# A change to a kernel

A Trainium2 kernel in raw Bass. Each change is traced through the code before it is run; then its result is given, and at the end why.

## The inputs

From the reference program:

~~~python
D_MODEL = 2048
BATCH = 1
SEQ = 256
DEPTH = 1
DEC_BATCH = 1
DEC_SEQ = 32
PAST_LEN = 128
CHUNK = 64
HEAD_DIM = 64
H_A = 12
KV_A = 4
H_IDX = 8
D_IDX = 64
TOPK_MAX = 256
H_B = 10
KV_B = 2
WINDOW = 128
B_PREV = WINDOW // CHUNK
H_C = 10
C_PREV = 8
C_REACH = C_PREV * CHUNK
C_MAX_REL = 256
D_MIX = (H_A + H_B + H_C) * HEAD_DIM
D_FF = 5504
N_BUCKETS = 32
T5_MAX_DIST = 1024
EPS = 1e-6
NEG = -1e30
ATTN_SCALE = HEAD_DIM ** -0.5
IDX_SCALE = (H_IDX * D_IDX) ** -0.5
SPLIT_WIDTHS = (H_A * HEAD_DIM, KV_A * HEAD_DIM, KV_A * HEAD_DIM, H_IDX * D_IDX, D_IDX, H_IDX,
                H_B * HEAD_DIM, KV_B * HEAD_DIM, KV_B * HEAD_DIM,
                H_C * HEAD_DIM, H_C * HEAD_DIM, H_C * HEAD_DIM)
D_IN = sum(SPLIT_WIDTHS)
kernel_name = 'hybrid_streaming_encoder_step'
_drawn_inputs = setup_inputs
def setup_inputs(seed: int = 0) -> dict:
    key = jax.random.key(seed)
    ks = jax.random.split(key, 20)
    nrm = lambda k, shape, s: jax.random.normal(k, shape, jnp.float32) * s
    n_b = min(WINDOW, PAST_LEN)
    n_c = min(C_REACH, PAST_LEN)
    return {
        'x_prompt': nrm(ks[0], (BATCH, SEQ, D_MODEL), 1.0),
        'x_sample': nrm(ks[1], (DEC_BATCH, DEC_SEQ, D_MODEL), 1.0),
        'cache_a_k': nrm(ks[2], (DEPTH, DEC_BATCH, PAST_LEN, KV_A, HEAD_DIM), 1.0),
        'cache_a_v': nrm(ks[3], (DEPTH, DEC_BATCH, PAST_LEN, KV_A, HEAD_DIM), 1.0),
        'cache_a_kidx': nrm(ks[4], (DEPTH, DEC_BATCH, PAST_LEN, D_IDX), 1.0),
        'cache_b_k': nrm(ks[5], (DEPTH, DEC_BATCH, n_b, KV_B, HEAD_DIM), 1.0),
        'cache_b_v': nrm(ks[6], (DEPTH, DEC_BATCH, n_b, KV_B, HEAD_DIM), 1.0),
        'cache_c_k': nrm(ks[7], (DEPTH, DEC_BATCH, n_c, H_C, HEAD_DIM), 1.0),
        'cache_c_v': nrm(ks[8], (DEPTH, DEC_BATCH, n_c, H_C, HEAD_DIM), 1.0),
        'w_in': nrm(ks[9], (DEPTH, D_MODEL, D_IN), D_MODEL ** -0.5),
        'w_out': nrm(ks[10], (DEPTH, D_MIX, D_MODEL), D_MIX ** -0.5),
        'qk_norm': 1.0 + nrm(ks[11], (DEPTH, 6, HEAD_DIM), 0.01),
        'sinks': nrm(ks[12], (DEPTH, H_B), 0.5),
        'c_rel_bias': nrm(ks[13], (DEPTH, 2 * C_MAX_REL + 1, H_C), 0.1),
        't5_rel_bias': nrm(ks[14], (N_BUCKETS, H_A + H_B), 0.1),
        'norm_gains': 1.0 + nrm(ks[15], (DEPTH, 3, D_MODEL), 0.01),
        'w_ffn_gate': nrm(ks[16], (DEPTH, 2, D_MODEL, D_FF), D_MODEL ** -0.5),
        'w_ffn_up': nrm(ks[17], (DEPTH, 2, D_MODEL, D_FF), D_MODEL ** -0.5),
        'w_ffn_down': nrm(ks[18], (DEPTH, 2, D_FF, D_MODEL), D_FF ** -0.5),
    }
def setup_inputs(seed=0):
    import zlib
    import numpy as np
    out = dict(_drawn_inputs(seed))
    spreads = {}
    factors = {'qk_norm': 5.254, 'sinks': 8.0, 'c_rel_bias': 7.729, 't5_rel_bias': 4.903}
    for name, (base, spread) in spreads.items():
        noise = np.random.default_rng([zlib.crc32(name.encode()), seed]).standard_normal(out[name].shape)
        drawn = base * np.exp(spread * noise) if base else spread * noise
        out[name] = __import__('jax').numpy.asarray(drawn.astype(out[name].dtype))
    for name, factor in factors.items():
        out[name] = (out[name] * factor).astype(out[name].dtype)
    return out
~~~

## The kernel

This version passes the check below. Parts that the changes do not touch are left out, as marked.

~~~python
from contextlib import ExitStack
import numpy as np
import concourse.bass as bass
from concourse import mybir
ALU = mybir.AluOpType
ACT = mybir.ActivationFunctionType
AX_X = mybir.AxisListType.X
F32 = mybir.dt.float32
F32R = mybir.dt.float32r
P = 128
HD = 64
CHUNK = 64
# ... lines 13 to 30 left out
class Phase:
    def __init__(self, name, strips, tiles, n0, ld0, **more):
        self.name, self.strips, self.tiles, self.n0, self.ld0 = name, strips, tiles, n0, ld0
        self.more = more
def plan_phases(d_tiles, f_tiles):
    phases, n, ld = [], 0, 0
    thirds = [f_tiles - 2 * (f_tiles // 3), f_tiles // 3, f_tiles // 3]
    def add(name, strips, tiles, **more):
        nonlocal n, ld
        phases.append(Phase(name, strips, tiles, n, 0 if name == "wo" else ld, **more))
        n += strips
        ld += 0 if name == "wo" else strips
    for ffn in range(2):
        f0 = 0
        for t, size in enumerate(thirds):
            add("up", 2 * size, d_tiles, ffn=ffn, f0=f0, size=size, first=t == 0)
# ... lines 47 to 53 left out
    for a, b in zip(phases, phases[1:]):
        a.next = b
    phases[-1].next = None
    return phases
def encoder_step(nc, xp, xs, cak, cav, caki, cbk, cbv, cck, ccv, w_in, w_out, qk_norm, sinks, c_bias, t5_bias,
                 gains, w_gate, w_up, w_down, onehot,
                 yt, pak, pav, paki, pbk, pbv, pck, pcv, sak, sav, saki, sbk, sbv, sck, scv):
    T_P, D = xp.shape[1:]
# ... lines 62 to 65 left out
    NT = T_P + T_S
    DT, FT = D // P, D_FF // P
# ... lines 68 to 71 left out
    phases = plan_phases(DT, FT)
    thirds = [p.more["size"] for p in phases if p.name == "up"][:3]
# ... lines 74 to 81 left out
    o_vb = o_kb + KV_B * HD
    o_qc = o_vb + KV_B * HD
    o_kc = o_qc + H_C * HD
    o_vc = o_kc + H_C * HD
    assert o_vc + H_C * HD == D_IN
    ctx = ExitStack()
    with ctx:
        def sb(name, shape, dt=F32, scope=ctx):
            return scope.enter_context(nc.sbuf_tensor(name, shape, dt))
        def sem(name):
            return ctx.enter_context(nc.semaphore(name))
        xT = sb("xT", [P, DT, NT])
        h_hi = sb("h_hi", [P, DT, NT], F32R)
        h_lo = sb("h_lo", [P, DT, NT], F32R)
        raw = [sb(f"raw{s}", [P, 16, P]) for s in range(2)]
        w_hi = [sb(f"w_hi{s}", [P, 16, P], F32R) for s in range(2)]
        w_lo = [sb(f"w_lo{s}", [P, 16, P], F32R) for s in range(2)]
# ... lines 99 to 104 stand in the diff
        mean_d = sb("mean_d", [P, P])
        mean_hd = sb("mean_hd", [P, P])
        mean_hd2 = sb("mean_hd2", [P, 2])
        eps = sb("eps", [P, 1])
        g_cols = sb("g_cols", [P, 3 * DT])
        qk_cols = sb("qk_cols", [P, 6])
        sink_rows = sb("sink_rows", [P, 2, 5])
        neg_sinks = sb("neg_sinks", [P, 2, 5])
        rstd = sb("rstd", [P, NT])
        sumsq = sb("sumsq", [P, NT])
        sqx = sb("sqx", [P, NT])
        sd_x = sb("sd_x", [P, NT])
        x_ssq = sb("x_ssq", [P, 3])
        x_sd = sb("x_sd", [P, 3])
        x_inv = sb("x_inv", [P, 3])
        warm = gu_hi[:, 0:2, :].rearrange("p k n -> p (k n)")[:, 0:512]
        x_square = gu_lo[:, 0:8, :].rearrange("p k n -> p (k n)")[:, 0:D]
        KEYS = T_P + PAST + T_S
        kt_a = sb("kt_a", [P, 2, KEYS])
        kt_b = sb("kt_b", [P, KEYS])
        kt_i = sb("kt_i", [P, KEYS])
        kc_cache = sb("kc_cache", [P, 5, P])
        v_a = sb("v_a", [P, 4, 2 * P])
        v_b = sb("v_b", [P, 4, P])
        with ExitStack() as scope:
            xrow = sb("xrow", [P, 3, D], F32, scope)
        with ExitStack() as scope:
            g_act = sb("g_act", [P, NT], F32, scope)
            g_sig = sb("g_sig", [P, NT], F32, scope)
            u_act = sb("u_act", [P, NT], F32, scope)
            gu = sb("gu", [P, NT], F32, scope)
            y_t = [sb(f"y_t{s}", [P, NT], F32, scope) for s in range(2)]
        z_prep = sb("z_prep", [P, 10, NT])
        z_q = [sb(f"z_q{s}", [P, NT]) for s in range(2)]
# ... lines 139 to 149 left out
        with ExitStack() as scope:
            gain_rows = sb("gain_rows", [3 * DT, P], F32, scope)
            t5_rows = sb("t5_rows", [T5_BUCKETS, H_A + H_B], F32, scope)
            hot = sb("hot", [T5_BUCKETS, VEC], F32, scope)
# ... lines 154 to 174 left out
        ld = [sem("strip_loaded0"), sem("strip_loaded1")]
# ... lines 176 to 178 left out
        hi_rdy = sem("w_hi_ready")
        lo_rdy = sem("w_lo_ready")
        used = sem("strip_multiplied")
        evac = sem("product_read")
        part_used = sem("wo_strip_half_multiplied")
        x_in = [sem(f"x_loaded{c}") for c in range(4)]
        xs_in = sem("x_sample_loaded")
        gains_in = sem("gains_loaded")
        small_in = sem("small_inputs_loaded")
        cache_in = sem("key_caches_loaded")
        vcache_in = sem("v_cache_loaded")
        pool_built = sem("pool_constants_cleared")
        consts = sem("constants_built")
        start_tr = sem("start_transposed")
# ... lines 193 to 198 stand in the diff
        x_sq = sem("first_x_squares_summed")
        x_sd_rdy = sem("first_x_deviation_ready")
        g_scaled = sem("first_gate_scaled")
        sqx_rdy = sem("x_squares_ready")
        acc_rdy = sem("x_squares_summed")
        hhi_rdy = sem("h_hi_ready")
        hlo_rdy = sem("h_lo_ready")
        rstd_rdy = sem("x_rstd_ready")
        sig_rdy = sem("silu_ready")
        gu_rdy = sem("gated_ready")
        guh_rdy = sem("gated_hi_ready")
        gul_rdy = sem("gated_lo_ready")
        m_done = sem("misc_bank_written")
# ... lines 212 to 244 left out
        y_out = [sem("y_stored0"), sem("y_stored1")]
        y_half = sem("last_y_first_rows_ready")
        pe_passed = sem("narrow_product_begins")
        pool_passed = sem("pool_passed_wait")
        dve_link = sem("vector_step")
        block = ctx.enter_context(nc.Block())
        bank_start = psum[2:7]
        TURNED = 1 + DT
        TOK = [slice(P, 2 * P), slice(0, P), slice(T_P, NT)]
        ROWS = [P, P, T_S]
        NKEY = [T_P, P, PAST + T_S]
        KEY0 = [0, 0, T_P]
        CONSTS = 2
        def strip_no(ph, j, s):
# ... lines 259 to 266 stand in the diff
            if ph.name == "prep" and j * 2 + s == ph.strips - 1:
                return ph.next, 0, 0
            if s == 0:
                return ph, j, 1
            if isinstance(j, int) and j == ph.strips // 2 - 1 and ph.name != "prep":
                return (ph.next, 0, 0) if ph.next else None
            return ph, j + 1, 0
        def bodies(eng, ph, body, peel_first=False, strips=2):
            count = ph.strips // strips
            start = int(peel_first)
            for j in range(start):
                body(j)
            with eng.Fori(start, count - 1) as i:
                body(i)
# ... lines 281 to 323 left out
        phase = {p.name: p for p in phases if p.name not in ("up", "down")}
# ... lines 325 to 349 left out
        def split_no(ph, j, s, half):
            if ph.name == "wo" and isinstance(j, int) and j == 1:
                return strip_no(ph, 1, 0) * 2 + (1 + s + 2 * half)
            return strip_no(ph, j, s) * 2 + (half + 1)
# ... lines 354 to 359 left out
        def wo_tiles(eng, ph, s, col, heads, first, last, landed):
            n = last - first
            if heads is None:
                r = (H_A + H_B) * HD + (first - 11) * P
                eng.dma_start(raw[buf(ph, s)][:, first:last, :],
                              w_out[0][r:r + n * P, col].rearrange("(k p) n -> p k n", p=P)).then_inc(landed, 16)
                return
            for c in range(2):
                r = heads[c] * HD
                eng.dma_start(raw[buf(ph, s)][c * HD:(c + 1) * HD, first:last, :],
                              w_out[0][r:r + n * HD, col].rearrange("(k p) n -> p k n", p=HD)).then_inc(landed, 16)
        def wo_a_heads(eng, ph, s, col, landed):
            for g in range(2):
                wo_tiles(eng, ph, s, col, (6 * g, 6 * g + 3), 3 * g, 3 * g + 3, landed)
        @block.sync
        def _(sp):
            sp.dma_start(xrow[0:T_S, 2, :], xs[0]).then_inc(xs_in, 16)
            def load_x(c):
                cols = slice(c * D // 4, (c + 1) * D // 4)
                sp.dma_start(xrow[:, 0:2, cols], xp[0, :, cols].rearrange("(t p) c -> p t c", p=P)).then_inc(x_in[c], 16)
            def pieces(ph, j, s):
                half = [slice(0, 8), slice(8, ph.tiles)]
                m = ph.more
# ... lines 383 to 394 stand in the diff
                    starts = [o_qi + i * P for i in range(4)] + [o_ki] + [o_ka + i * P for i in range(4)] + [o_kb, o_vb]
                    return [(raw[buf(ph, s)][:, k, :], w[:, k, starts[t]:starts[t] + P]) for k in half]
                raise AssertionError(ph.name)
            def w_in_cols(ph, s, cols):
                w = w_in[0].rearrange("(k p) n -> p k n", p=P)
                r = raw[buf(ph, s)]
                if len(cols) == 1:
                    return [(r[:, k, :], w[:, k, cols[0]]) for k in (slice(0, 8), slice(8, 16))]
# ... lines 403 to 409 stand in the diff
            for ph in phases:
                if ph.name in ("up", "down"):
                    first = 1 if ph.n0 == 0 else 0
                    if first:
                        load_x(0)
                        load_x(1)
                        halves = pieces(ph, 0, 0)
                        load(ph, 0, 0, halves[:1], first_in)
                        load_x(2)
# ... lines 419 to 424 stand in the diff
                        sp.dma_start(hot[:, :], onehot).then_inc(small_in, 16)
                        sp.dma_start(sink_rows[:, :, :].rearrange("p a b -> p (a b)"), bass.AP(sinks.tensor, 0, [[0, P], [1, H_B]])).then_inc(small_in, 16)
                        sp.dma_start(kt_a[:, :, T_P:T_P + PAST], cak.rearrange("(t p) k -> p t k", p=P)).then_inc(cache_in, 16)
                        for c in range(2):
                            sp.dma_start(kt_i[c * HD:(c + 1) * HD, T_P:T_P + PAST], caki).then_inc(cache_in, 16)
                        sp.dma_start(kt_b[:, T_P:T_P + PAST], cbk).then_inc(cache_in, 16)
# ... lines 431 to 437 stand in the diff
                    for t in range(ph.strips):
                        load(ph, t // 2, t % 2)
                elif ph.name == "cb":
                    with sp.Fori(0, 5) as i:
                        load(ph, i * 2, 0, w_in_cols(ph, 0, [bass.ds(i * P + o_kc, P)]))
                        load(ph, i * 2, 1, w_in_cols(ph, 1, [bass.ds(i * P + o_qc, P)]))
                        load(ph, i * 2 + 1, 0, w_in_cols(ph, 0, [bass.ds(i * HD + o_qb, HD), bass.ds(i * HD + (o_qb + 5 * HD), HD)]))
                        load(ph, i * 2 + 1, 1, w_in_cols(ph, 1, [bass.ds(i * P + o_vc, P)]))
                elif ph.name == "a":
                    with sp.Fori(0, 3) as i:
                        for s in range(2):
                            c = o_qa + s * 6 * HD
                            load(ph, i, s, w_in_cols(ph, s, [bass.ds(i * HD + c, HD), bass.ds(i * HD + (c + 3 * HD), HD)]))
                else:
                    def wo_loads(j, ph=ph):
                        for s in range(2):
                            sp.wait_ge(lo_rdy, strip_no(ph, j, s) * 2 - 2)
                            col = bass.ds(j * 2 * P + s * P, P)
                            if isinstance(j, int):
                                wo_a_heads(sp, ph, s, col, ld_wo[s])
                            wo_tiles(sp, ph, s, col, (H_A, H_A + 5), 6, 11, ld_wo[s])
                            wo_tiles(sp, ph, s, col, None, 11, 16, ld_wo[s])
                    wo_loads(0)
                    wo_loads(1)
                    for half in range(2):
                        for s in range(2):
                            sp.wait_ge(lo_rdy, split_no(ph, 1, s, half))
                            col = slice((4 + s) * P, (5 + s) * P)
                            if half == 0:
                                wo_tiles(sp, ph, s, col, (H_A + 2, H_A + 7), 8, 11, ld_half[s])
                                wo_tiles(sp, ph, s, col, None, 11, 16, ld_half[s])
                            else:
                                wo_a_heads(sp, ph, s, col, ld_wo[s])
                                wo_tiles(sp, ph, s, col, (H_A, H_A + 5), 6, 8, ld_wo[s])
                    with sp.Fori(3, ph.strips // 2) as j:
                        wo_loads(j)
            sp.wait_ge(evac, phases[-1].n0 + DT)
            sp.dma_start(yt[(DT - 1) * P:DT * P, P:NT], y_t[1][:, P:NT]).then_inc(y_out[1], 16)
# ... lines 476 to 482 left out
        def _(pe):
            def products(ph, j, s, rhs, ks, n, first_k, last_k, when=None, bank=None):
                for k in ks:
# ... lines 486 to 488 left out
                    b = buf(ph, s)
                    out = (bank or bank_w[b])[:, 0:NT]
                    pe.matmul(out, w_hi[b][:, k, :], hi, start=(k == first_k), stop=False)
                    pe.matmul(out, w_hi[b][:, k, :], lo, start=False, stop=False)
                    mm = pe.matmul(out, w_lo[b][:, k, :], hi, start=False, stop=(k == last_k))
                return mm
            def strip(ph, j, s, rhs, when=None, part=(0, None)):
                n = strip_no(ph, j, s)
# ... lines 497 to 499 left out
                if a < 8:
                    if a == 0:
                        pe.wait_ge(lo_rdy, n * 2 + 1)
                    mm = products(ph, j, s, rhs, range(a, min(b, 8)), n, 0, ph.tiles - 1, when)
                if b > 8:
                    if a <= 8:
                        pe.wait_ge(lo_rdy, n * 2 + 2)
# ... lines 507 to 511 left out
            def gu_rhs(k):
                return gu_hi[:, k, :], gu_lo[:, k, :]
# ... lines 514 to 520 left out
            def x_norm(index):
                pe.wait_ge(acc_rdy, DT * (index + 1))
                misc_begin([0, 1, MISC_END][index])
                if index == 0:
                    for rows, cols in ((P, slice(0, P)), (P, slice(P, T_P)), (T_S, slice(T_P, NT))):
                        mm = pe.matmul(bank_m[:, cols], mean_d[0:rows, :], sumsq[0:rows, cols], start=True, stop=True)
# ... lines 527 to 550 left out
            def scores(U, r, b, q, kt, paired):
# ... lines 552 to 555 left out
                for c in range(2):
                    half = slice(c * HD, (c + 1) * HD)
                    mm = pe.matmul(bank_s[c][0:ROWS[r], b * T_P:b * T_P + NKEY[r]], q[half, TOK[r]],
                                   kt[half, KEY0[r]:KEY0[r] + NKEY[r]], start=True, stop=True)
# ... lines 560 to 636 left out
            def last_bodies():
                order = [11, 12, 13, 14, 15, 8, 9, 10, 6, 7, 0, 3, 1, 4, 2, 5]
                def wo(j, s, first, last):
                    ph, ks = phase["wo"], order[first:last]
                    n, bank = strip_no(ph, j, s), wo_bank(j, s)
                    if first == 0:
                        if isinstance(j, int) and j == 2:
                            pe.wait_ge(evac, strip_no(ph, 0, s) + 1)
# ... lines 645 to 650 left out
                        pe.wait_ge(lo_rdy, split_no(ph, j, s, 0))
                    def when(k):
                        if k == order[8]:
                            pe.wait_ge(lo_rdy, split_no(ph, j, s, 1))
# ... lines 655 to 725 left out
                with pe.Fori(3, phase["wo"].strips // 2) as j:
                    wo(j, 0, 0, 16)
                    wo(j, 1, 0, 16)
            def prep_items(step):
                for it in PREP_ITEMS.get(step, []):
                    if it[0] == "n":
                        head_sum(misc_no[it], norm_no[it])
                    elif it[0] == "v":
                        tile, strips = {"va0": (2, 8), "va1": (3, 9), "vb": (9, 11)}[it[1]]
                        pe.wait_ge(evac, phase["prep"].n0 + strips)
# ... lines 736 to 744 left out
                    elif it[0] == "i":
# ... lines 746 to 750 left out
                        for c in range(2):
                            half = slice(c * HD, (c + 1) * HD)
                            mm = pe.matmul(psum[2 + u % 2 * 2 + c][0:ROWS[r], 0:NKEY[r]],
                                           z_prep[half, 4 + t, TOK[r]], kt_i[half, KEY0[r]:KEY0[r] + NKEY[r]],
# ... lines 755 to 763 left out
            def turn_x(k, plain):
# ... lines 765 to 767 left out
                for t in range(3):
                    src = xrow[:, t, k * P:(k + 1) * P]
# ... lines 770 to 801 left out
            for ph in phases:
                if ph.name == "up":
                    if ph.more["first"]:
# ... lines 805 to 820 left out
                    with pe.Fori(2 if ph.n0 == 0 else 1 if ph.more["first"] else 0, ph.strips // 2) as j:
                        strip(ph, j, 0, h_rhs)
                        strip(ph, j, 1, h_rhs)
                elif ph.name == "down":
# ... lines 825 to 830 left out
                    with pe.Fori(0, ph.strips // 2) as j:
# ... lines 832 to 834 left out
                elif ph.name == "prep":
# ... lines 836 to 838 left out
                    for t in range(2, ph.strips):
# ... lines 840 to 842 left out
                elif ph.name == "cb":
# ... lines 844 to 852 left out
                    with pe.Fori(2, 5) as i:
# ... lines 854 to 865 left out
        def k_place(name):
# ... lines 867 to 871 left out
            rows = slice(t * P, (t + 1) * P)
            return kt_a[:, t, :], pak[rows, :], sak[rows, :], 0
        @block.scalar
        def _(act):
            act.dma_start(gain_rows[:, :], gains[0].rearrange("g (k p) -> (g k) p", p=P)).then_inc(gains_in, 16)
            def split(at, halves=(0, 1)):
                if at is None:
                    return
                ph, j, s = at
                n = strip_no(ph, j, s)
                if 0 in halves:
                    if ph.name == "wo" and isinstance(j, int) and j == 2:
                        act.wait_ge(ld_half[s], 16 * 3)
# ... lines 885 to 891 stand in the diff
                        act.wait_ge(used, n - 1)
                if 1 in halves and ph.name == "wo" and isinstance(j, int) and j in (1, 2):
                    if j == 2:
                        act.wait_ge(ld_wo[s], wo_landed(j))
                    act.wait_ge(used, n - 1)
                for half in halves:
                    k = half_tiles(ph, half)
# ... lines 899 to 905 stand in the diff
                act.activation(sqx[:, :], xT[:, j, :], ACT.Square).then_inc(sqx_rdy, 1)
                h_upper(index, j)
            def h_upper(index, j):
                act.activation(h_hi[:, j, :], xT[:, j, :], ACT.Copy, scale=g_cols[:, bass.ds(j + index * DT, 1)]).then_inc(hhi_rdy, 1)
            def x_norm(index):
                m = [0, 1, MISC_END][index]
                act.wait_ge(m_done, m + 1)
                if index:
                    act.wait_ge(rstd_rdy, index)
                act.activation(sd_x[:, :], bank_m[:, 0:NT], ACT.Sqrt, bias=eps[:, :]).then_inc(m_free, 1)
            def squares(z, n_done):
                act.wait_ge(evac, n_done)
                act.activation(sq[:, :], z, ACT.Square).then_inc(sq_rdy, 1)
# ... lines 919 to 938 left out
            def place_v(m, v, cols):
                act.wait_ge(m_done, m + 1)
                act.activation(v[:, 0:2, cols], misc_bank(m)[:, 0:2 * P].rearrange("p (t c) -> p t c", t=2), ACT.Copy)
                act.activation(v[0:T_S, 3, cols], misc_bank(m)[0:T_S, 2 * P:3 * P], ACT.Copy).then_inc(m_free, 1)
            def exps(U, u, sink, sign=1.0):
# ... lines 944 to 946 left out
                for c in range(2):
                    a = act.activation(s_buf[slot][0:m, c, 0:n], s_buf[slot][0:m, c, 0:n], ACT.Exp, bias=nmax[b][0:m, c:c + 1], scale=sign,
                                       accum_out=esum[b][0:m, c:c + 1])
# ... lines 950 to 952 left out
            def copy_t(U, u):
# ... lines 954 to 958 left out
                if r < 2:
                    k = 4 - 2 * r
                    a = act.activation(p_t[r][:, 0:k, :], pt[:, 0:k, :], ACT.Copy)
                else:
                    act.activation(p_t[r][:, 0:2, 0:T_S], pt[:, 0:2, 0:T_S], ACT.Copy)
                    a = act.activation(p_t[r][0:T_S, 2:4, 0:T_S], pt[0:T_S, 2:4, 0:T_S], ACT.Copy)
                a.then_inc(c_done, 1)
            def out_hi(U, p, tile):
                act.wait_ge(pv_done, U + (3 * p + 3))
                act.activation(o_hi[:, tile, :], bank_o[:, 0:NT], ACT.Copy).then_inc(ohi_rdy, 1)
            def prep_items(step):
                for it in PREP_ITEMS.get(step, []):
# ... lines 971 to 979 left out
                    elif it[0] == "w":
                        act.wait_ge(m_done, misc_no[it] + 1)
                        act.activation(w_tok[:, 0:2, :], misc_bank(misc_no[it])[:, 0:2 * H_IDX].rearrange("p (t c) -> p t c", t=2), ACT.Copy)
                        act.activation(w_tok[0:T_S, 2, :], misc_bank(misc_no[it])[0:T_S, 2 * H_IDX:3 * H_IDX], ACT.Copy).then_inc(m_free, 1)
# ... lines 984 to 1041 left out
            def first_split(half):
                act.wait_ge((first_in, ld[0])[half], 16)
                act.activation(w_hi[0][:, 8 * half:8 * half + 8, :], raw[0][:, 8 * half:8 * half + 8, :], ACT.Copy).then_inc(hi_rdy, 1)
            act.wait_ge(warm_rdy, 1)
            act.activation(x_sd[:, :], warm[:, 0:3].bitcast(F32), ACT.Copy)
            act.wait_ge(start_cp, 1)
            for k in range(DT):
                act.wait_ge(start_tr, 2 + k)
                tile = bank_start[(1 + k) % len(bank_start)][:, 0:NT]
                act.activation(h_hi[:, k, :], tile, ACT.Copy, scale=g_cols[:, k:k + 1]).then_inc(hhi_rdy, 1)
                if copied_by_act(k):
                    act.activation(xT[:, k, :], tile, ACT.Copy).then_inc(x_cp_act, 1)
                if k in (5, 9):
                    first_split(k // 9)
            def x_squares(t):
                rows = (P, P, T_S)[t]
                if t:
                    act.wait_ge(x_sq, t)
                act.activation(x_square[0:rows, :], xrow[0:rows, t, :], ACT.Square, accum_out=x_ssq[0:rows, t:t + 1]).then_inc(x_sq, 1)
            def x_deviation():
                act.wait_ge(x_sq, 3)
                act.activation(x_sd[:, 0:2], x_ssq[:, 0:2], ACT.Sqrt, bias=eps[:, :], scale=1.0 / D)
                act.activation(x_sd[0:T_S, 2:3], x_ssq[0:T_S, 2:3], ACT.Sqrt, bias=eps[0:T_S, :], scale=1.0 / D).then_inc(x_sd_rdy, 1)
            for ph in phases:
                if ph.name == "up":
                    F0 = sum(p.more["size"] for p in phases[:phases.index(ph)] if p.name == "up")
                    def body(j, ph=ph, F0=F0):
                        F = j + F0
                        n = strip_no(ph, j, 0)
                        begin = isinstance(n, int) and n == 0
                        if not (isinstance(n, int) and n == 2):
# ... lines 1073 to 1082 stand in the diff
                            x_norm(2 * ph.more["ffn"])
                        act.wait_ge(evac, n + 1)
                        if not (isinstance(F, int) and F == 0):
                            act.wait_ge(gu_rdy, F)
                        act.activation(g_sig[:, :], g_act[:, :], ACT.Silu).then_inc(sig_rdy, 1)
                        if not begin:
                            split(following(ph, j, 1))
                        act.wait_ge(gu_rdy, F + 1)
                        act.activation(gu_hi[:, j, :], gu[:, :], ACT.Copy).then_inc(guh_rdy, 1)
                    bodies(act, ph, body, peel_first=2 if ph.n0 == 0 else ph.more["first"])
                elif ph.name == "down" or ph.name == "wo":
                    index = 1 if ph.name == "down" else 2
                    h_after = ph.name == "wo" or (ph.more["last"] and ph.more["ffn"] == 0)
                    final = ph.next is None
# ... lines 1097 to 1099 left out
                    def body(j, ph=ph, index=index, h_after=h_after, final=final):
                        for s in range(2):
# ... lines 1102 to 1117 left out
                            if h_after:
                                act.wait_ge(evac, strip_no(ph, j, s) + 1)
# ... lines 1120 to 1124 left out
                elif ph.name == "prep":
# ... lines 1126 to 1131 left out
                    for t in range(2, ph.strips):
                        split(following(ph, t // 2, t % 2))
                        prep_items(t)
                elif ph.name == "cb":
# ... lines 1136 to 1144 left out
                    with act.Fori(2, 4) as i:
# ... lines 1146 to 1151 left out
        @block.vector
        def _(dve):
            steps = [0]
            def link(ins):
                steps[0] += 1
                ins.then_inc(dve_link, 1)
                dve.wait_ge(dve_link, steps[0])
            def split(at, halves=(0, 1)):
                if at is None:
                    return
                ph, j, s = at
                n = strip_no(ph, j, s)
                for half in halves:
# ... lines 1165 to 1171 stand in the diff
                dve.wait_ge(sqx_rdy, H + (1 - DT))
                dve.wait_ge(acc_rdy, H)
                dve.tensor_tensor(sumsq[:, :], sumsq[:, :], sqx[:, :], ALU.add).then_inc(acc_rdy, 1)
                dve.wait_ge(hhi_rdy, H + 1)
                dve.scalar_tensor_tensor(h_lo[:, j, :], xT[:, j, :], g_cols[:, bass.ds(j + index * DT, 1)],
                                         h_hi[:, j, :].bitcast(F32), ALU.mult, ALU.subtract).then_inc(hlo_rdy, 1)
            def x_norm(index, n):
                m = [0, 1, MISC_END][index]
                dve.wait_ge(m_free, m + 1)
                if n:
                    dve.wait_ge(evac, n)
                dve.reciprocal(rstd[:, :], sd_x[:, :]).then_inc(rstd_rdy, 1)
                dve.wait_ge(rstd_rdy, index + 1)
            def read(n, b, dst, rows=slice(0, P), cols=slice(0, NT)):
                dve.wait_ge(used, n + 1)
                return dve.tensor_tensor(dst, bank_w[b][rows, cols], rstd[rows, cols], ALU.mult)
            def finish(name, m, q):
# ... lines 1189 to 1194 left out
                for dst, cols, rows in places:
                    ins = dve.scalar_tensor_tensor(dst, z[rows, cols], qk_cols[rows, gain:gain + 1], rinv[rows, cols], ALU.mult, ALU.mult)
                ins.then_inc(qk_rdy, 1)
            def set_inverses(m, b, keys, pairs):
# ... lines 1199 to 1203 left out
                if keys:
# ... lines 1205 to 1210 left out
                    for dst, cols, rows in places:
                        ins = dve.scalar_tensor_tensor(dst, z[rows, cols], qk_cols[rows, gain:gain + 1], rinv[rows, cols], ALU.mult, ALU.mult)
                    ins.then_inc(qk_rdy, 1)
            def smax(kind, body, u):
# ... lines 1215 to 1246 left out
                else:
# ... lines 1248 to 1253 left out
                    dve.tensor_tensor(snk[b][0:m, :], nmax[b][0:m, :], ns, ALU.subtract).then_inc(mx_rdy, 1)
# ... lines 1255 to 1268 left out
            def out_lo(body, p, tile):
                dve.wait_ge(ohi_rdy, body * 2 + (p + 1))
                dve.tensor_tensor(o_lo[:, tile, :], bank_o[:, 0:NT], o_hi[:, tile, :].bitcast(F32), ALU.subtract).then_inc(olo_rdy, 1)
# ... lines 1272 to 1287 left out
            def last_bodies():
# ... lines 1289 to 1291 left out
                def part(x, half):
                    split(run_strip(x), (half,))
                def scales(m, p, body):
                    set_inverses(m, body, False, (p,))
                def whole(j, t):
                    dve.wait_ge(qn_rdy, j * 2 + (9 + t))
                    read(phase["a"].n0 + j * 2 + t, buf(phase["a"], t), z_q[t][:, :]).then_inc(evac, 1)
# ... lines 1299 to 1353 left out
            def top_keys(r, first, last):
                m, n, rounds = ROWS[r], NKEY[r], (K_P if r < 2 else K_S) // 8
                acc = idx_acc[r][0:m, :]
                if first == 0:
# ... lines 1358 to 1361 left out
                for _ in range(first, last):
# ... lines 1363 to 1367 left out
            for tile, value in ((mean_d[:, :], 1.0 / D), (eps[:, :], EPS), (mean_hd[:, :], 0.0),
# ... lines 1369 to 1373 left out
            def start_copy(turned, dst, src_cols, rows=slice(0, P), last=True):
                dve.wait_ge(start_tr, turned + 1)
                ins = dve.tensor_copy(dst, bank_start[turned % len(bank_start)][rows, src_cols])
# ... lines 1377 to 1380 left out
            for k in range(DT):
# ... lines 1382 to 1386 left out
                    dve.tensor_copy(xT[:, k, :], tile)
                dve.scalar_tensor_tensor(h_lo[:, k, :], tile, g_cols[:, k:k + 1], h_hi[:, k, :].bitcast(F32),
                                         ALU.mult, ALU.subtract).then_inc(hlo_rdy, 1)
                if k in (5, 9):
                    split((phases[0], 0, 0), (k // 9,))
            def x_inverse():
                dve.wait_ge(x_sd_rdy, 1)
                dve.reciprocal(x_inv[:, 0:2], x_sd[:, 0:2])
                link(dve.reciprocal(x_inv[0:T_S, 2:3], x_sd[0:T_S, 2:3]))
                for t, (rows, cols) in enumerate(((P, slice(0, P)), (P, slice(P, T_P)), (T_S, slice(T_P, NT)))):
                    ins = dve.tensor_scalar(sumsq[0:rows, cols], ident[0:rows, 0:rows], x_inv[0:rows, t:t + 1], None, ALU.mult)
                ins.then_inc(acc_rdy, DT)
            def first_pair():
# ... lines 1400 to 1411 stand in the diff
                dve.wait_ge(evac, 2)
                dve.tensor_tensor(g_act[:, :], sqx[:, :], rstd[:, :], ALU.mult).then_inc(g_scaled, 1)
                dve.tensor_tensor(u_act[:, :], sd_x[:, :], rstd[:, :], ALU.mult).then_inc(rstd_rdy, 1)
                dve.wait_ge(rstd_rdy, 1)
            def place_others():
                n = TURNED
                start_copy(n, vec_t5[:, :], slice(0, VEC), slice(0, H_A + H_B))
                dve.wait_ge(small_in, 16 * 5)
                link(dve.tensor_scalar(neg_sinks[:, :, :].rearrange("p a b -> p (a b)"), sink_rows[:, :, :].rearrange("p a b -> p (a b)"),
                                       -1.0, None, ALU.mult))
            for ph in phases:
                if ph.name == "up":
                    F0 = sum(p.more["size"] for p in phases[:phases.index(ph)] if p.name == "up")
                    def body(j, ph=ph, F0=F0):
                        F = j + F0
                        n = strip_no(ph, j, 0)
# ... lines 1428 to 1430 left out
                        else:
                            if not (isinstance(n, int) and n == 2):
                                split(following(ph, j, 0))
                            if ph.more["first"] and isinstance(j, int) and j == 0:
# ... lines 1435 to 1437 left out
                            read(n, buf(ph, 0), g_act[:, :]).then_inc(evac, 1)
# ... lines 1439 to 1441 left out
                            read(n + 1, buf(ph, 1), u_act[:, :]).then_inc(evac, 1)
# ... lines 1443 to 1450 left out
                        dve.tensor_tensor(gu_lo[:, j, :], gu[:, :], gu_hi[:, j, :].bitcast(F32), ALU.subtract).then_inc(gul_rdy, 1)
                    bodies(dve, ph, body, peel_first=2 if ph.n0 == 0 else ph.more["first"])
                elif ph.name in ("down", "wo"):
# ... lines 1454 to 1462 left out
                    def body(j, ph=ph, index=index, factor=factor, h_after=h_after, final=final):
                        for s in range(2):
                            n = strip_no(ph, j, s)
# ... lines 1466 to 1474 left out
                            src = (wo_bank(j, s) if early else None) or bank_w[buf(ph, s)]
                            if final and isinstance(d, int) and d == DT - 1:
                                dve.scalar_tensor_tensor(dst[:, 0:P], bank_w[buf(ph, s)][:, 0:P], factor, xT[:, d, 0:P], ALU.mult, ALU.add)\
                                   .then_inc(y_half, 1)
                                dve.scalar_tensor_tensor(dst[:, P:NT], bank_w[buf(ph, s)][:, P:NT], factor, xT[:, d, P:NT], ALU.mult, ALU.add)\
# ... lines 1480 to 1491 left out
                        if early and j == 0:
                            split((ph, 2, 0), (0,))
                            dve.wait_ge(evac, strip_no(ph, 0, 1) + 1)
# ... lines 1495 to 1497 left out
                elif ph.name == "prep":
                    def body(j, ph=ph):
                        n = strip_no(ph, j, 0)
# ... lines 1501 to 1503 left out
                        read(n, buf(ph, 0), z_prep[:, 4 + j * 2, :]).then_inc(evac, 1)
                        split(following(ph, j, 1))
                        read(n + 1, buf(ph, 1), z_prep[:, 4 + j * 2 + 1, :]).then_inc(evac, 1)
# ... lines 1507 to 1510 left out
                    b = buf(ph, 0)
                    read(n, b, zw, rows=slice(HD, HD + H_IDX))
                    for copy in range(2):
                        for cols, first in ((slice(0, T_P), 0), (slice(T_P, NT), T_P + PAST)):
                            dst = kt_i[copy * HD:(copy + 1) * HD, first:first + cols.stop - cols.start]
                            ins = read(n, b, dst, rows=slice(0, HD), cols=cols)
                    ins.then_inc(evac, 1)
                    dve.wait_ge(evac, n + 1)
                    for t in range(5, ph.strips):
                        split(following(ph, t // 2, t % 2))
                        dst = z_prep[:, t - 5 if t < 9 else t - 1, :]
                        read(ph.n0 + t, buf(ph, t % 2), dst).then_inc(evac, 1)
                        dve.wait_ge(evac, ph.n0 + t + 1)
                        prep_items(t)
                elif ph.name == "cb":
                    zs = [z_k, z_q[0], z_q[1], z_v]
                    for t in range(4):
                        split(following(ph, t // 2, t % 2))
                        read(ph.n0 + t, buf(ph, t % 2), zs[t][:, :]).then_inc(evac, 1)
                        dve.wait_ge(evac, ph.n0 + t + 1)
                        prep_items(11 + t)
                    def body(i, ph=ph):
                        n = i * 4 + ph.n0
                        m = i * MISC_CB + (MISC_CB0 - MISC_CB)
                        def whole(t):
# ... lines 1536 to 1541 left out
                            read(n + t, buf(ph, t % 2), zs[t][:, :]).then_inc(evac, 1)
# ... lines 1543 to 1547 left out
                    with dve.Fori(2, 4) as i:
# ... lines 1549 to 1553 left out
        def _(pool):
# ... lines 1555 to 1561 left out
            pool.memset(xrow[T_S:2 * T_S, 2, :], 0.0).then_inc(xs_padded, 1)
            pool.memset(xrow[2 * T_S:P, 2, :], 0.0).then_inc(xs_padded, 1)
# ... lines 1564 to 1573 left out
            def windows(first, step, count, apart):
                return bass.AP(vec_dram.tensor, first * VEC, [[step * VEC, count], [1, P], [apart * VEC, 2], [1, T_P]])
# ... lines 1576 to 1614 left out
            def store_v(m, v, cols, prompt, sample, first):
                pool.wait_ge(m_free, m + 1)
                settled()
                pool.dma_start(prompt.rearrange("(t p) c -> p t c", p=P), v[:, first:2, cols]).then_inc(v_out, 16)
                pool.dma_start(sample, v[0:T_S, 3, cols]).then_inc(v_out, 16)
            def store_k(kt, prompt, sample, first):
                pool.dma_start(prompt, kt[:, first:T_P]).then_inc(k_out, 16)
# ... lines 1622 to 1629 left out
            prep = next(p for p in phases if p.name == "prep")
# ... lines 1631 to 1634 left out
            cb = next(p for p in phases if p.name == "cb")
            a_ph = next(p for p in phases if p.name == "a")
# ... lines 1637 to 1675 left out
            with pool.Fori(1, 4) as i:
                attend(i, ("c", "b"), i + 1, i * MISC_CB + MISC_CB0, "cb")
            attend(4, ("a0", "a1"), 0, MISC_A0, "a")
            with pool.Fori(5, 7) as i:
                attend(i, ("a0", "a1"), i - 4, None, "a")
            wo_ph = phase["wo"]
            with pool.Fori(3, wo_ph.strips // 2) as j:
                for s in range(2):
                    pool.wait_ge(lo_rdy, strip_no(wo_ph, j, s) * 2 - 2)
# ... lines 1685 to 1729 left out
~~~

## The check

Each version is built for the chip and then run in the instruction-level simulator with its race detector on. The run must end, and the outputs must be finite and agree with the reference within bounds. A version can fail by a data race, a semaphore race, a deadlock, NaN or inf, wrong values, a read of memory that it has not written, or a refusal by the build. The simulator fills memory that was never written with NaN and refuses most reads of bytes that still belong to an earlier tile.

## Change 1, to the kernel above

~~~diff
--- before.py
+++ after.py
@@ -99,6 +99,8 @@
         with ExitStack() as ffn_scope:
             gu_hi = sb("gu_hi", [P, thirds[0], NT], F32R, ffn_scope)
             gu_lo = sb("gu_lo", [P, thirds[0], NT], F32R, ffn_scope)
+        with ExitStack() as scope:
+            raw_second = [sb(f"raw_second{s}", [P, 16, P], F32, scope) for s in range(2)]
         o_hi = sb("o_hi", [P, 16, NT], F32R)
         o_lo = sb("o_lo", [P, 16, NT], F32R)
         ident = sb("ident", [P, P])
@@ -193,6 +195,7 @@
         start_cp = sem("start_copied")
         vec_out = sem("bias_vectors_stored")
         first_in = sem("first_half_strip_loaded")
+        second_in = [sem("second_pair_strip_loaded0"), sem("second_pair_strip_loaded1")]
         warm_rdy = sem("warm_tile_set")
         xs_padded = sem("x_sample_padded")
         x_cp_act = sem("x_copied_by_scalar")
@@ -259,8 +262,16 @@
             return j * 2 + (ph.n0 + s)
         def buf(ph, s):
             return (ph.n0 + s) % 2
-        def loaded(ph, j, s):
-            return j * 32 + ((ph.ld0 + s) // 2 * 32 + (32 if buf(ph, s) else 16))
+        def raw_tile(ph, j, s):
+            n = strip_no(ph, j, s)
+            return raw_second[s] if isinstance(n, int) and n in (2, 3) else raw[buf(ph, s)]
+        def strip_landed(eng, ph, j, s):
+            n = strip_no(ph, j, s)
+            if isinstance(n, int) and n in (2, 3):
+                eng.wait_ge(second_in[s], 32)
+                return
+            elsewhere = 0 if isinstance(n, int) and n < 2 else 32
+            eng.wait_ge(ld[buf(ph, s)], j * 32 + ((ph.ld0 + s) // 2 * 32 + (32 if buf(ph, s) else 16) - elsewhere))
         def half_tiles(ph, half):
             return (slice(0, 8), slice(8, ph.tiles))[half ^ (ph.name == "wo")]
         def following(ph, j, s):
@@ -383,12 +394,12 @@
                 if ph.name == "up":
                     w = (w_gate if s == 0 else w_up)[0, m["ffn"]].rearrange("(k p) n -> p k n", p=P)
                     col = bass.ds(j * P + m["f0"] * P, P)
-                    return [(raw[buf(ph, s)][:, k, :], w[:, k, col]) for k in half]
+                    return [(raw_tile(ph, j, s)[:, k, :], w[:, k, col]) for k in half]
                 if ph.name == "down":
                     f0, f1 = m["f0"], m["f0"] + m["size"]
                     w = w_down[0, m["ffn"], f0 * P:f1 * P].rearrange("(k p) n -> p k n", p=P)
                     col = bass.ds(j * 2 * P + s * P, P)
-                    return [(raw[buf(ph, s)][:, k, :], w[:, k, col]) for k in half]
+                    return [(raw_tile(ph, j, s)[:, k, :], w[:, k, col]) for k in half]
                 w = w_in[0].rearrange("(k p) n -> p k n", p=P)
                 if ph.name == "prep":
                     t = j * 2 + s
@@ -403,7 +414,9 @@
                 return [(r[:, :, c * HD:(c + 1) * HD], w[:, :, cols[c]]) for c in range(2)]
             def load(ph, j, s, what=None, landed=None):
                 n = strip_no(ph, j, s)
-                if not (isinstance(n, int) and n < 2):
+                if isinstance(n, int) and n in (4, 5):
+                    sp.wait_ge(lo_rdy, (n - 3) * 2)
+                elif not (isinstance(n, int) and n < 4):
                     sp.wait_ge(lo_rdy, n * 2 - 2)
                 for dst, src in what or pieces(ph, j, s):
                     sp.dma_start(dst, src).then_inc(landed or ld[buf(ph, s)], 16)
@@ -419,6 +432,8 @@
                         load(ph, 0, 0, halves[1:])
                         load_x(3)
                         load(ph, 0, 1)
+                        load(ph, 1, 0, landed=second_in[0])
+                        load(ph, 1, 1, landed=second_in[1])
                         for c in range(2):
                             sp.dma_start(qk_cols[c * HD:(c + 1) * HD, :], qk_norm).then_inc(small_in, 16)
                         sp.dma_start(t5_rows[:, :], t5_bias).then_inc(small_in, 16)
@@ -431,7 +446,9 @@
                         sp.dma_start(kc_cache[:, :, :], cck.rearrange("(t p) k -> p t k", p=P)).then_inc(cache_in, 16)
                         sp.dma_start(v_a[:, 2, :], cav[0, 0].rearrange("t h d -> t (h d)")).then_inc(vcache_in, 16)
                         sp.dma_start(v_b[:, 2, :], cbv[0, 0].rearrange("t h d -> t (h d)")).then_inc(vcache_in, 16)
-                    with sp.Fori(first, ph.strips // 2) as j:
+                        load(ph, 2, 0)
+                        load(ph, 2, 1)
+                    with sp.Fori(3 * first, ph.strips // 2) as j:
                         load(ph, j, 0)
                         load(ph, j, 1)
                 elif ph.name == "prep":
@@ -885,7 +902,7 @@
                     elif ph.name == "wo":
                         act.wait_ge(ld_wo[s], wo_landed(j))
                     else:
-                        act.wait_ge(ld[buf(ph, s)], loaded(ph, j, s))
+                        strip_landed(act, ph, j, s)
                     if ph.name == "wo" and isinstance(j, int) and j in (1, 2):
                         act.wait_ge(part_used, 2 * j + (s - 1))
                     elif not (isinstance(n, int) and n < 2):
@@ -899,7 +916,7 @@
                     b = buf(ph, s)
                     if half == 1 and ph.name == "wo" and not (isinstance(j, int) and j < 3):
                         act.wait_ge(ld_pool[s], (j - 2) * (16 * WO_A_LOADS))
-                    act.activation(w_hi[b][:, k, :], raw[b][:, k, :], ACT.Copy).then_inc(hi_rdy, 1)
+                    act.activation(w_hi[b][:, k, :], raw_tile(ph, j, s)[:, k, :], ACT.Copy).then_inc(hi_rdy, 1)
             def h_tile(index, j):
                 H = j + DT * index
                 act.wait_ge(acc_rdy, H)
@@ -1073,10 +1090,10 @@
                             split(following(ph, j, 0))
                         if begin:
                             x_squares(0)
+                            split((ph, 1, 0))
                             x_squares(1)
                             x_squares(2)
                             x_deviation()
-                            split((ph, 1, 0))
                             split((ph, 1, 1))
                             act.wait_ge(g_scaled, 1)
                         elif ph.more["first"] and isinstance(j, int) and j == 0:
@@ -1165,7 +1182,7 @@
                     k = half_tiles(ph, half)
                     dve.wait_ge(hi_rdy, split_no(ph, j, s, half))
                     b = buf(ph, s)
-                    dve.tensor_tensor(w_lo[b][:, k, :], raw[b][:, k, :], w_hi[b][:, k, :].bitcast(F32), ALU.subtract)\
+                    dve.tensor_tensor(w_lo[b][:, k, :], raw_tile(ph, j, s)[:, k, :], w_hi[b][:, k, :].bitcast(F32), ALU.subtract)\
                        .then_inc(lo_rdy, 1)
             def h_tile(index, j):
                 H = j + DT * index
@@ -1400,12 +1417,12 @@
                 split((phases[0], 0, 1))
                 dve.wait_ge(used, 1)
                 dve.tensor_copy(sqx[:, :], bank_w[0][:, 0:NT]).then_inc(evac, 1)
-                x_inverse()
                 split((phases[0], 1, 0))
                 dve.wait_ge(used, 2)
                 dve.tensor_copy(sd_x[:, :], bank_w[1][:, 0:NT]).then_inc(evac, 1)
+                x_inverse()
+                split((phases[0], 1, 1))
                 place_others()
-                split((phases[0], 1, 1))
                 dve.wait_ge(m_done, 1)
                 dve.tensor_scalar(rstd[:, :], bank_m[:, 0:NT], float(D), None, ALU.mult).then_inc(m_free, 1)
                 dve.wait_ge(m_free, 1)
~~~

### Trace

1. The diff, hunk by hunk:
 - Hunk 1: `raw_second` s=0,1, [P,16,P] F32, in a scope that closes at once, between `gu_hi`/`gu_lo` and `o_hi`.
 - Hunk 2: semaphores `second_in[0]`, `second_in[1]`.
 - Hunk 3: `loaded` replaced by `raw_tile` and `strip_landed`; strips 2 and 3 move to `raw_second`, and `ld` counts change.
 - Hunk 4: `pieces` uses `raw_tile`.
 - Hunk 5: `load` waits change for strips 2 to 5.
 - Hunk 6: sync loads strips 2 and 3 early, into `second_in`.
 - Hunk 7: strips 4 and 5 loaded after the caches; the loop starts at 3 in the first phase.
 - Hunks 8, 9: scalar split uses `strip_landed` and `raw_tile`.
 - Hunk 10: scalar `split((ph, 1, 0))` moves between `x_squares(0)` and `x_squares(1)`.
 - Hunk 11: vector split reads `raw_tile`.
 - Hunk 12: vector order in `first_pair`: `x_inverse` later, `split(1,1)` before `place_others`.

2. Sizes. `NT` is 256+32 = 288, one row 1152 bytes per partition. `FT` = 5504/128 = 43, so `thirds` = 15, 14, 14. `gu_hi` and `gu_lo` take 15×1152 = 17280 bytes each. Each `raw_second` takes 16×128×4 = 8192, the pair 16384. `o_hi` and `o_lo` take 18432 each.

3. Where does `raw_second` lie? `ffn_scope` has closed when it is allocated, and its own scope closes before `o_hi`. Closing a scope frees its bytes, so all three begin at one base B. Could nothing be reused instead? `xT`, `h_*`, `raw`, `w_*` are 18432×3 + 16384 + 32768 = 104448; adding gu 34560, `raw_second` 16384, o 36864 gives 192256; `kt_*`, `kc_cache`, `v_*` add 15360 and `xrow` 24576, total 232192. That is over the roughly 208 KiB (212992) the Trainium skill's SBUF page gives as usable, so reuse is how this kernel fits. Layout: `raw_second[0]` = B..B+8192, `raw_second[1]` = B+8192..B+16384, `gu_hi` = B..B+17280, `gu_lo` from B+17280. The peak does not grow, since `o_hi`/`o_lo` already cover more; space closes.

4. What else lives at B during the start? `x_square` is the first 8192 bytes of `gu_lo`, B+17280..B+25472, so it misses `raw_second`. The other view is `warm = gu_hi[:, 0:2, :]...[:, 0:512]`: 2048 bytes, B..B+2048. That is k = 0 to 3 of `raw_second[0]`. Its uses must therefore be ordered against the new load.

5. Counts on `ld`. Strip 0: half 0 goes to `first_in`, half 1 gives `ld[0]` 16; `strip_landed` asks 0+16-0 = 16. Strip 1: `ld[1]` 32, asked 32. Strips 2 and 3: two loads of 16 each on `second_in[s]`, asked 32. Strip 4: `ld[0]` becomes 16+32 = 48, asked 64+16-32 = 48. Strip 5: `ld[1]` 64, asked 64+32-32 = 64. Strip 6: 80, asked 96+16-32 = 80. Later phases lose the same 32 on each buffer, and two strips per buffer pair never arrive there, so the constant holds. `wo` has its own semaphores. This closes.

6. Can a load overwrite `raw` too early? Strip 4 writes `raw[0]` after `lo_rdy` ≥ 2, when strip 0's two vector splits have ended, and each of those waited on `hi_rdy`. Strip 5 waits for 4, strips 0 and 1. Strip 6 waits 6×2-2 = 10, strips 0 to 4. Closed by `sp.wait_ge(lo_rdy, (n - 3) * 2)`. Two loads in flight never share a half-filled count either: strip 4 issues only once strip 0's `ld[0]` wait has passed.

7. Loop coverage: first phase has 30 strips, j = 0..14. j = 0, 1, 2 are issued explicitly and the loop covers 3..14. Later phases have `first` = 0, so start 0. Complete.

8. Reads of `raw_second` as strips 2 and 3. Scalar waits for `second_in[s]` ≥ 32 and for `used` ≥ 1 or 2 before writing `w_hi`; vector waits `hi_rdy`. Is `gu_hi[:, 0, :]` written too soon over it? Scalar writes it after `gu_rdy` ≥ 1, behind its own strip 2 and 3 copies; vector splits both in `first_pair`, before `g_scaled`, which scalar waits on in body 0. Closed by `act.wait_ge(g_scaled, 1)`.

9. Reordering on scalar: strip 2 now splits before `x_squares(1)`. It needs `used` ≥ 1, from strip 0's product, whose inputs (`h_hi`, `h_lo`, splits of strip 0) do not need the squares. Vector: `split(1,0)`, `used` ≥ 2, then `x_inverse`. A cycle would need the tensor engine's `x_norm(0)` to precede strip 1's product, since that waits on `acc_rdy`. Lines 805 to 820, which settle that position, are left out; no finding is drawn. Scalar's `split(1,1)` after `x_deviation` needs only `used` ≥ 2.

10. Back to `warm`. Who orders the load of strip 2 behind its uses? Scalar does `act.wait_ge(warm_rdy, 1)` and then `act.activation(x_sd[:, :], warm[:, 0:3].bitcast(F32), ACT.Copy)`, which reads B..B+12. So somebody also writes `warm` before raising `warm_rdy`; the writer is in left-out lines, but the scalar read is printed.

11. The sync stream up to the new load: `xrow` sample load, `load_x(0)`, `load_x(1)`, `load(ph, 0, 0, halves[:1], first_in)`, `load_x(2)`, `load(ph, 0, 0, halves[1:])`, `load_x(3)`, `load(ph, 0, 1)`, `load(ph, 1, 0, landed=second_in[0])`. Does any wait stand there? In `load`, n = 0, 1 and 2 all fall under `elif not (isinstance(n, int) and n < 4)` and skip the wait. `load_x` and `pieces` have none. Sync therefore reaches the write to B..B+4096 (half 0, k 0 to 7) without waiting on any engine.

12. Could order come from the other side? Scalar's read of `warm` waits only on `warm_rdy`; it does not wait for `second_in[0]`, and the load does not wait for `warm_rdy`. Earlier loads on the same queue do not help: they wait on no engine. The later `second_in[0]` wait orders the strip's consumers behind the DMA, not the DMA behind the scalar read. In the old code strip 2 went into `raw[0]` behind `lo_rdy` ≥ 2, and `warm`'s bytes were next written by scalar itself as `gu_hi`.

13. Does elapsed time hide it? The new load stands behind several transfers, so it would probably land after `warm` has been used, and values would then be right. The Trainium skill's DMA page makes the completion semaphore the available ordering and says nothing orders DMAs across engines; its overview calls unsynchronised access to the same memory a hazard. The pair of accesses is unordered on every schedule.

14. Weighing. Counts, buffer reuse and loop coverage close. The tensor engine's placement of `x_norm(0)` stays unseen and carries a small hang risk. Met first, and independent of schedule, is the DMA write into `raw_second[0]` over the first 2048 bytes of `gu_hi`, which scalar still reads as `warm`. The race detector is expected to report that unordered pair near the start of the run.

Verdict before the run: it fails with a data race (chance of passing: 10 in 100).

### Result

The version failed with a data race.

~~~text
RaceCondition: Single-core race (core 0)
WRITE(raw_second0) without proper synchronization with prior op READ(gu_hi) which is PE instruction #11, but this WRITE is only synchronized with PE instructions through #0. The current op is SDMA packets on HWDGE queue of SP (qSPDynamicHW) engines 0,1,2,3,4,5,6,7,8,9,10,11,12,13,14,15 (#9 on engine 0).
Prior Instruction I-858 :  PE Matmult out=[dt.float32@bank7_set:[[512, 128], [1, 512]]] in=[dt.float32r@gu_hi_set:[[4320, 128], [1, 512]], dt.float32r@gu_hi_set:[[4320, 128], [1, 128]]] start_tensor_calc=True stop_tensor_calc=True tile_size=(128, 128) tile_position=(0, 0) 
Current Instruction I-61 :  SP DMACopy out=[dt.float32@raw_second0_set:[[2048, 128], [128, 8], [1, 128]]] in=[dt.float32@in_w_ffn_gate_set+128:[[5504, 128], [704512, 8], [1, 128]]] queue=qSPDynamicHW mode=Copy oob_is_err=True cce_op=AluOpType.bypass single_packet=False ant_dge_precooked=True  update:S[second_pair_strip_loaded0]+=16
~~~

## Trying a fix

Step 12 found the unordered load. `I-61`, half 0 of strip 2, writes `raw_second0`; the prior read of `gu_hi`, PE #11 (`I-858`), is a matmul over 512 and 128 columns, `warm`'s second reader beside scalar. Moving `warm` clear of `raw_second` frees both readers.

~~~diff
--- before.py
+++ after.py
@@ -120,5 +120,5 @@
         x_sd = sb("x_sd", [P, 3])
         x_inv = sb("x_inv", [P, 3])
-        warm = gu_hi[:, 0:2, :].rearrange("p k n -> p (k n)")[:, 0:512]
+        warm = gu_lo[:, 8:10, :].rearrange("p k n -> p (k n)")[:, 0:512]
         x_square = gu_lo[:, 0:8, :].rearrange("p k n -> p (k n)")[:, 0:D]
         KEYS = T_P + PAST + T_S
~~~

`warm` moves to B+26496..B+28544, past `raw_second` (end B+16384) and `x_square` (end B+25472). No allocation, wait or count changes, and `gu_lo` tiles 8 and 9 are next written by body 8, long after the warm products. Left-out lines could hold another early use of those bytes, and the hidden place of `x_norm(0)` could make the later `x_inverse` deadlock. Both look less likely than a pass. Chance of passing: 85 in 100.

The patched version passed the check.

The pass confirms that `warm` in `gu_lo` no longer meets either `raw_second` tile; the patched version was not run on a chip. The patch cures the fault: it adds no wait and gives up no overlap. "`gu_lo` tiles 8 and 9 are next written by body 8" is false: `gu_lo[:, j, :]` in body 8 writes tile 8, and body 9 writes tile 9. The pass also rules out the feared `x_inverse` deadlock in the simulator. No other printed view needs mending.

## Why change 1 failed

The rule is the checker's: a write to reused bytes needs an order after their earlier readers and writers, whatever tensor name each access carries. A completion semaphore orders what follows a DMA, and leaves the DMA itself unordered after earlier readers.

Before the change, no printed DMA touched the bytes of `gu_hi` early.

The Trainium skill's overview calls unsynchronised access a real hazard. Harm on a chip is unclear: the warm product's use is left out, and the load queues behind nine transfers.

The trace in hindsight. Steps 10 to 12 decided it. The trace named the scalar read of `warm` as the conflicting access; the message names a PE matmul, from lines left out, so only the reported reader differs.

The reported race confirms that `raw_second[0]` and `gu_hi` share bytes, as the layout of step 3 has it. Step 9 says that scalar's `split(1,1)` needs only `used` ≥ 2; it also waits for `second_in[1]` ≥ 32, as step 8 has it. Step 9's doubt about `x_norm(0)` rested on left-out lines; the patched version keeps that order and ends, so it does not hang in the simulator. Step 13's view that the load would probably land late was a guess, which no run shows.

To carry over. When a load is moved ahead of its waits into bytes reused from a closed scope, list every view of the earlier tensor, warm-up operands included, and find what orders the new write after each of their reads and writes, or move the view to bytes that the load does not cover.
